# A change to a kernel

A Trainium2 kernel in raw Bass. Each change is traced through the code before it is run; then its result is given, and at the end why.

## The inputs

From the reference program:

~~~python
D_MODEL = 1024
BATCH = 1
SEQ = 256
DEPTH = 2
GRID_W = 64
CTX_LEN = 256
N_Q_HEADS = 8
N_KV_HEADS = 2
HEAD_DIM = 64
ATTN_WIDTH = N_Q_HEADS * HEAD_DIM
KV_WIDTH = N_KV_HEADS * HEAD_DIM
Q_BLOCK = 128
ROPE_THETA = 10000.0
POOL_WINDOWS = (2, 4, 8, 16)
N_POOL_GROUPS = 4
POOL_GROUP_DIM = 128
POOL_WIDTH = N_POOL_GROUPS * POOL_GROUP_DIM
MIX_IN_WIDTH = ATTN_WIDTH + 2 * KV_WIDTH + POOL_WIDTH
MIX_OUT_WIDTH = ATTN_WIDTH + POOL_WIDTH
CONV_WIDTH = D_MODEL
CONV_K = 3
N_EXPERTS = 16
EXPERT_FF = 1024
CAPACITY_FACTOR = 2
NORM_EPS = 1e-6
DEEPNORM_ALPHA = (2 * DEPTH) ** 0.25
DEEPNORM_BETA = (8 * DEPTH) ** -0.25
H_A = 8
NOPE = 64
ROPE_D = 32
V_A = 64
Q_LORA = 256
KV_LORA = 128
W_A = H_A * V_A
H_B = 8
HD_B = 64
W_B = H_B * HD_B
H_C = 8
HD_C = 64
W_C = H_C * HD_C
DECAY_LORA = 64
AAA_LORA = 64
MV_LORA = 32
SHIFT_COLS = 3 * W_C + DECAY_LORA + AAA_LORA
RWKV_DECAY_SCALE = 0.606531
GN_EPS = 64e-5
EPS = 1e-6
NEG_INF = -1e30
IN_COLS = sum(IN_SIZES)
def setup_inputs(seed=0):
    out = dict(first_inputs(seed))
    for name, value in second_inputs(seed + 1).items():
        if name != "x":
            out[name + "_2"] = value
    return out
def setup_inputs(seed=0):
    import zlib
    import numpy as np
    out = dict(_drawn_inputs(seed))
    spreads = {}
    factors = {'ctx': 8.0,
     'c_ctx': 3.175,
     'b_mod': 5.926,
     'q_norm_g': 8.0,
     'k_norm_g': 8.0,
     'pool_scale': 8.0,
     'mla_qa_g_2': 8.0,
     'mla_kva_g_2': 8.0,
     'mla_q_g_2': 8.0,
     'mla_knope_g_2': 8.0,
     'mla_krope_g_2': 8.0,
     'fox_q_g_2': 8.0,
     'fox_k_g_2': 8.0,
     'rwkv_k_k_2': 4.613,
     'rwkv_lnx_g_2': 6.202,
     'rwkv_lnx_b_2': 6.457}
    for name, (base, spread) in spreads.items():
        noise = np.random.default_rng([zlib.crc32(name.encode()), seed]).standard_normal(out[name].shape)
        drawn = base * np.exp(spread * noise) if base else spread * noise
        out[name] = __import__('jax').numpy.asarray(drawn.astype(out[name].dtype))
    for name, factor in factors.items():
        out[name] = (out[name] * factor).astype(out[name].dtype)
    return out
~~~

## The kernel

This version passes the check below. Parts that the changes do not touch are left out, as marked.

~~~python
from contextlib import ExitStack
import numpy as np
import concourse.bass as bass
from concourse import mybir
F32 = mybir.dt.float32
U32 = mybir.dt.uint32
ALU = mybir.AluOpType
ACT = mybir.ActivationFunctionType
AX_X = mybir.AxisListType.X
P = 128
T = 256
TT = T // P
D = 1024
KD = D // P
# ... lines 15 to 18 left out
HALF = 512
# ... lines 20 to 31 left out
LEVELS = 6
# ... lines 33 to 40 left out
BRANCHES = (2, 0, 1)
# ... lines 42 to 53 left out
    parts, at = [], {}
# ... lines 55 to 64 left out
    parts, at = [], {}
# ... lines 66 to 87 left out
    parts, at = [], {}
# ... lines 89 to 108 left out
    parts, at = [], {}
# ... lines 110 to 124 left out
    parts, at = [], {}
# ... lines 126 to 160 left out
    def up(self, *key):
        self.value += 1
        self.marks[key] = self.value
        return self.handle, 1
    def again(self, *key):
        return self.handle, 1
    def at(self, *key):
        return self.handle, self.marks.get(key, 1)
# ... lines 169 to 177 left out
MOD_GROUPS = {"front": [(0, j) for j in range(4)],
# ... lines 179 to 186 left out
MOD_BEHIND = (("early", 0, 1), ("early", 1, 2), ("late", 0, 2), ("late", 2, 4), ("late", 4, 6), ("late", 6, 6))
# ... lines 188 to 201 left out
    def modulation(group, first=0, end=None):
# ... lines 203 to 252 left out
def two_block_program(nc, w, out, cum_rows, marks, order):
# ... lines 254 to 259 left out
    for n, (key, _) in enumerate(order):
# ... lines 261 to 271 left out
        before = latest.get(place[n])
# ... lines 273 to 276 left out
    for key, shape in order:
# ... lines 278 to 284 left out
    with ExitStack() as ctx:
        def sb(name, cols, dt=F32):
            return ctx.enter_context(nc.sbuf_tensor(name, [P, cols], dt))
# ... lines 288 to 299 left out
        ps_t = ctx.enter_context(nc.psum_tensor("ps", [P, 8 * HALF], F32))
        def bank(b, n=HALF):
            return ps_t[:, b * HALF:b * HALF + n]
# ... lines 303 to 311 left out
        class Scratch:
            def __init__(self, at=0):
                self.top = at
            def take(self, cols, *dims):
                v = arena[:, self.top:self.top + cols]
                self.top += cols
                assert self.top <= ARENA, self.top
                if len(dims) == 1:
                    v = v.rearrange("p (a n) -> p a n", a=dims[0])
                if len(dims) == 2:
                    v = v.rearrange("p (a b n) -> p a b n", a=dims[0], b=dims[1])
                if len(dims) == 3:
                    v = v.rearrange("p (a b c n) -> p a b c n", a=dims[0], b=dims[1], c=dims[2])
                return v
        signals = {}
        def S(name):
            if name not in signals:
                handle = ctx.enter_context(nc.semaphore(name))
                signals[name] = Signal(handle, marks.setdefault(name, {}))
            return signals[name]
        landed = [ctx.enter_context(nc.semaphore(f"weights_landed{s}")) for s in range(WIDE + 2)]
        used = ctx.enter_context(nc.semaphore("weights_used"))
# ... lines 334 to 343 left out
        def slot(key, *dims):
            k, n = view[key] or (EG, D)
            return room(number[key], k * n).rearrange("p (k n) -> p k n", k=k)
        def has_landed(key):
            n = number[key]
            return landed[place[n]], arrived[n]
        def consumed(key):
            return used, number[key] + 1
# ... lines 352 to 359 left out
        m0.update(prob=sc.take(1024, 2), prob_t=sc.take(1024, 2), stat=sc.take(64))
# ... lines 361 to 363 left out
        m0.update(ut=sc.take(2048, KD), uc=sc.take(2048, KD))
        m0.update(sq=sc.take(512), sd=sc.take(512), xn=sc.take(512), t1=sc.take(512), t2=sc.take(512))
# ... lines 366 to 375 left out
        ff.update(wk=Scratch().take(256), chosen=Scratch(256).take(256), rank=Scratch(512).take(256), ut=Scratch(4096).take(2048, KD))
# ... lines 377 to 408 left out
        s2 = dict(ht=sc.take(2048, KD), oc=sc.take(1024, 4))
        low = sc.top
        s2.update(rkv=sc.take(3072, 3, 4), wal=sc.take(256))
        raw0 = sc.top
        s2.update(raw=sc.take(2 * 4 * 257, 2, 4), diff=sc.take(1024, 4), vd=sc.take(256), nu=sc.take(1024, 4))
        v_first = gate_t[:, 0:1024].rearrange("p (j t) -> p j t", j=4)
        merged = ln_t[:, :].rearrange("p (k t) -> p k t", k=KD)
# ... lines 416 to 419 left out
        for n in ("lw", "L", "a", "kk", "kmod", "eLm", "eN", "eH", "tmp"):
            rw[n] = sc.take(512)
        sg = Scratch(x0)
        rw.update(gb=sg.take(1024, 4, 2), gk=sg.take(1024, 4, 2))
        rw.update(eL=sc.take(512), kr=sc.take(1024, 2, 2, 2))
        b0 = sc.top
        rw.update(bt=sc.take(512, 2), kt=sc.take(512, 2), bh=sc.take(512, 2), kh=sc.take(512, 2), bonus=sc.take(512))
        rw.update(inv=sc.take(1024, 2, 2, 4))
        g0 = sc.top
        rw.update(prod=sc.take(512, 2, 4), lev0=sc.take(512, 4, 2), wk=sc.take(1024, 4, 2), v_tok=sc.take(512, 4, 2),
                  bh_tok=sc.take(512, 4, 2), kh_tok=sc.take(512, 4, 2), y=sc.take(512, 2), z=sc.take(512, 2),
                  odd=sc.take(256, 2, 2), even=sc.take(384, 3, 2), state=sc.take(256, 2, 2))
        rw["gh"] = Scratch(g0).take(1024, 4, 2)
        rw["lev1"] = Scratch(b0).take(512, 4, 2)
# ... lines 434 to 436 left out
        keep = Scratch(21760)
        oa, gates_kept = keep.take(1024, 4), keep.take(2048, KD)
        pairs = [(jj, tt) for tt in range(2) for jj in range(2)]
        sc = Scratch(low)
        at2 = dict(oa=oa, ob=gate_t[:, D:2 * D].rearrange("p (j t) -> p j t", j=4), cq=sc.take(512, 2), ckv=sc.take(256),
                   q=sc.take(2048, 8), k=sc.take(2048, 8), v=sc.take(1024, TT), fq=sc.take(1024, 4), fk=sc.take(1024, 4),
                   fv=sc.take(1024, TT))
        at2_sq = sc.top
        at2.update(sq=sc.take(1024, 2), sd=sc.take(1024, 2))
        ff_at = sc.top
        at2.update(xn=sc.take(512), t1=sc.take(512), t2=sc.take(512), score=sc.take(768, 2), prob=sc.take(768, 2),
                   prob_t=sc.take(768, 2), stat=sc.take(64))
        tk = dict(lat=at2["prob_t"].rearrange("p a n -> p (a n)").rearrange("p (a n) -> p a n", a=TT),
                  q=[at2[n].rearrange("p a n -> p (a n)").rearrange("p (h n) -> p h n", h=H2) for n in ("score", "prob")],
                  k=[x.rearrange("p (h n) -> p h n", h=H2) for x in (at2["prob_t"].rearrange("p a n -> p (a n)"), Scratch(ff_at).take(768))],
                  fq=[at2["sd"][:, a] for a in range(TT)], fk=[sc.take(512), Scratch(ff_at + 768).take(512)],
                  sq=at2["sq"].rearrange("p a n -> p (a n)"), ss=sc.take(64, 8), lat_ss=sc.take(8), gate=sc.take(48, 3),
                  t1=Scratch(at2_sq + 768).take(256, H2), t2=Scratch(ff_at + 1280).take(256, H2), rows=at2["cq"][0:16, 0, 0:P])
        at2["cum"] = Scratch(at2_sq).take(2048, TT * H2)
        at2["decay"] = Scratch(ff_at).take(1536, 2, 2)
        at2["mt"] = at2["t2"]
        merge_late = sc.take(3072, 12)
        assert sc.top <= 21760, sc.top
        late = at2["fk"].rearrange("p j t -> p (j t)")
# ... lines 461 to 466 stand in the diff
            if b == 2:
                return merge_late[:, 2 * i:2 * i + 2]
            if i >= 2:
                return merge_late[:, 4 + 2 * i:6 + 2 * i]
            return tab2[:, n_second + i * 2 * T:n_second + (i + 1) * 2 * T].rearrange("p (j t) -> p j t", j=2)
        def merge_done(l, b, i):
            if b == 0:
                return S("fill_act").at(l, 6 + i)
            if b == 1 and i < 2:
                return S("fill_act").at(l, 10 + i)
            return S("weave_act").at(l, 6 + i if b == 2 else 8 + i)
        def fill_jobs(l):
            jobs = [(("in", l, "gate_c"), i, s2["oc"][:, 2 * i:2 * i + 2]) for i in range(2)]
# ... lines 480 to 501 left out
        def made_in(name, a):
            if name == "q":
                o = 0 if a else 4 * HALF
                return ps_t[:, o:o + 768].rearrange("p (h n) -> p h n", h=H2)
# ... lines 506 to 521 left out
        def _(sp):
            n = 0
            while n < len(order):
                key, shape = order[n]
                if occupant[n] is not None:
                    sp.wait_ge(used, occupant[n] + 1)
                elif n >= widened:
                    sp.wait_ge(*consumed(("mix_in", 2)))
                    sp.wait_ge(*S("norm_dve").at("out", ("first", 2)))
                if key[0] == "expert":
                    _, layer, s = key
                    src = w["experts"][layer][s // (3 * KD), s % (3 * KD)]
                    if place[n] == HALVED:
                        sp.wait_ge(*S("post_pool").at("h", layer, 1))
                        for i, part in enumerate(halves_of(n)):
                            sp.dma_start(part, src[:, i * 2 * D:(i + 1) * 2 * D]).then_inc(landed[HALVED], 16)
                    else:
                        if place[n] == WHOLE:
                            sp.wait_ge(*S("post_act").at("centered", layer))
                        sp.dma_start(room(n, EG * D), src).then_inc(landed[place[n]], 16)
# ... lines 542 to 554 left out
            for a in range(TT):
                sp.wait_ge(*S("second_dve").at("residual", 1, a))
# ... lines 557 to 559 left out
        def _(act):
# ... lines 561 to 566 left out
            def mod_part(l, j):
                if (l, j) != mod_unit((l, j))[-1]:
                    return
                act.wait_ge(*consumed(("mod", l, j)))
                if mod_before((l, j), 2):
                    act.wait_ge(*S("mod_pe").at("fold", *mod_before((l, j), 2)))
                A(parts[mod_half((l, j))], bank(mod_bank((l, j))), ACT.Copy).then_inc(*S("mod_act").up("part", l, j))
            def turned(name, dst, a, scale, bias):
                act.wait_ge(*S("turn_pe").at(name, a, 0))
                for k in range(4):
                    src = bank(4 + 2 * a)[:, k * P:(k + 1) * P]
                    if bias is None:
                        A(dst[:, k, a * P:(a + 1) * P], src, ACT.Copy, scale=scale(k)).then_inc(*S("turn_act").up(name, a, k))
# ... lines 580 to 593 left out
            def pool_mean(g):
                act.wait_ge(*S("pool_pe").at("mean", g))
                A(m0["pooled"][:, g], bank(6 + g % 2, T), ACT.Copy).then_inc(*S("pool_act").up("mean", g))
            def attention0():
# ... lines 598 to 602 left out
                for w_ in range(10):
# ... lines 604 to 622 left out
                    if 1 <= w_ <= 8:
                        for hh in range(2):
# ... lines 625 to 628 left out
                            A(m0["prob_t"][:, hh], bank((6, 3)[hh]), ACT.Copy).then_inc(*Sa.up("prob_t", 0, v))
# ... lines 630 to 644 left out
            def router_norm(l):
# ... lines 646 to 653 left out
                for a, half in ((0, 0), (0, 1), (1, 0)):
                    act.wait_ge(*Sp.at("turned", l, a, half))
                    A(ff["ut"][:, 4 * half:4 * half + 4, a * P:(a + 1) * P], bank(4 + 2 * a + half).rearrange("p (k n) -> p k n", k=4),
                      ACT.Copy).then_inc(*S("route_act").up("ut", l, a, half))
                deviation(1)
            def ffn(l):
# ... lines 660 to 670 left out
                with act.Fori(0, NG) as g:
# ... lines 672 to 675 left out
                    act.wait_ge(used, g * (3 * KD) + (base + KD))
                    A(ff["hg"], ps_t[:, 0:2 * HALF], ACT.Silu).then_inc(*Sx.up("silu"))
# ... lines 678 to 682 left out
            def layer_norm(l, a):
# ... lines 684 to 686 left out
                act.wait_ge(*(S("second_dve").at("residual", l - 1, a) if l else S("post_dve").at("h", 1, 1, a)))
# ... lines 688 to 692 left out
            def layer_turn(l, a):
                turned(f"sec{l}", s2["ht"], a, lambda k: PC(f"norm_g{l}", k), None)
            def second(l):
                Sa, Sp, Sv = S("second_act"), S("second_pe"), S("second_dve")
                if l:
                    for a in range(TT):
                        layer_norm(l, a)
                        layer_turn(l, a)
                else:
                    layer_turn(l, 1)
                for n in range(4):
                    act.wait_ge(*consumed(("in", l, "rkv", n) if n < 3 else ("in", l, "lora")))
# ... lines 705 to 707 left out
                    if n < 3:
                        src = ps_t[:, 2 * n * HALF:(2 * n + 2) * HALF].rearrange("p (j t) -> p j t", j=4)
                        A(s2["raw"][:, n % 2, :, 1:257], src, ACT.Copy).then_inc(*Sa.up("raw", l, n))
                    else:
                        A(s2["raw"][:, 1, 0, 1:257], bank(6, T), ACT.Copy).then_inc(*Sa.up("raw", l, n))
                nc.scalar.preload_act_table_set("sigmoid_and_others")
                act.wait_ge(*Sv.at("mixed", l, 3))
                A(s2["wal"][0:64], s2["wal"][0:64], ACT.Tanh).then_inc(*Sa.up("tanh", l))
                if l:
                    act.wait_ge(*Sp.at("v_down"))
                    A(s2["vd"][0:32], bank(2, T)[0:32], ACT.Copy).then_inc(*Sa.up("v_down"))
                    for j in range(4):
                        act.wait_ge(*Sp.at("v_up"))
                        A(s2["nu"][:, j], bank(4 + j // 2)[:, j % 2 * T:j % 2 * T + T], ACT.Sigmoid, bias=PC("v0", j)
                          ).then_inc(*Sa.up("nu", j))
# ... lines 723 to 728 stand in the diff
                src = bank(fill_bank(n)).rearrange("p (j t) -> p j t", j=2)
                if key[2] == "merge":
                    A(dst, src, ACT.Tanh, scale=0.5).then_inc(*S("fill_act").up(l, n))
                else:
                    A(dst, src, ACT.Silu).then_inc(*S("fill_act").up(l, n))
            def recurrence(l, p):
                Sa, Sp, Sv, So = S("rwkv_act"), S("rwkv_pe"), S("rwkv_dve"), S("rwkv_pool")
                K = (l, p)
                def filled(point):
# ... lines 738 to 766 left out
                A(rw["ga"], bank(3)[:, T:2 * T].rearrange("p (r n) -> p r n", r=4), ACT.Copy).then_inc(*Sa.up("ga", *K))
                for i, (n, c) in enumerate((("v_tok", 0), ("bh_tok", 0), ("kh_tok", 0), ("wk", 64))):
                    act.wait_ge(*Sp.at("tok", *K, i))
                    A(rw[n][:, :, :, c:c + 64], bank(4 + i % 2).rearrange("p (r h c) -> p r h c", r=4, h=2), ACT.Copy
# ... lines 771 to 779 left out
                A(rw["wk"][:, :, :, 0:64], bank(4).rearrange("p (r h n) -> p r h n", r=4, h=2), ACT.Copy).then_inc(*Sa.up("w1", *K))
# ... lines 781 to 783 left out
                for c in range(2):
                    A(rw["y"].rearrange("p j (a c t) -> p c (j a) t", a=2, c=2)[:, c], bank(c, T).rearrange("p (r t) -> p r t", r=4),
                      ACT.Copy).then_inc(*Sa.up("y0", *K, c))
                act.wait_ge(*Sp.at("carried", *K, 0))
                A(rw["even"], bank(5, 384).rearrange("p (x j n) -> p x j n", x=3, j=2), ACT.Copy).then_inc(*Sa.up("even", *K))
                act.wait_ge(*Sp.at("carried", *K, 1))
                A(rw["odd"], bank(4, 256).rearrange("p (x j n) -> p x j n", x=2, j=2), ACT.Copy).then_inc(*Sa.up("odd", *K))
# ... lines 791 to 802 left out
            def attention_parts(l):
# ... lines 804 to 808 left out
                def latent(a):
                    act.wait_ge(*(consumed(("in", l, "latent")) if a else Tp.at("latent", l)))
# ... lines 811 to 815 left out
                def square(name, a):
# ... lines 817 to 823 left out
                    src = made_in(name, a)
                    A(squares_of(name, a).rearrange("p (h n) -> p h n", h=H2), src, ACT.Square).then_inc(*Ta.up("square", l, *u))
# ... lines 826 to 828 left out
                def evacuate(name, a):
                    act.wait_ge(*Tp.at("turned", l, name, a))
                    if name in "qk":
                        A(at2[name][0:96, 0:4, a * P:(a + 1) * P], bank(turned_in(name, a, 0))[0:96].rearrange("p (j t) -> p j t", j=4),
                          ACT.Copy, scale=PC(f"m{name}_g{l}", 0, 96)).then_inc(*Ta.up("out", l, name, a))
                    else:
                        A(at2[name][:, :, a * P:(a + 1) * P], bank(turned_in(name, a, 0)).rearrange("p (j t) -> p j t", j=4),
                          ACT.Copy, scale=PC(f"{name}_g{l}")).then_inc(*Ta.up("out", l, name, a))
# ... lines 837 to 851 left out
                for j in range(2):
                    A(at2["cq"][:, j], bank(2)[:, j * T:(j + 1) * T], ACT.Copy, scale=PC(f"qa_g{l}", j)).then_inc(*Ta.up("cq", l, j))
# ... lines 854 to 884 left out
            def weave_out(l, n):
                key, i, dst = weave_jobs(l)[n]
                act.wait_ge(*(consumed(key) if i else S("weave_pe").at(l, n)))
# ... lines 888 to 890 left out
                else:
                    A(dst, bank(fill_bank(n)), ACT.Copy).then_inc(*S("weave_act").up(l, n))
# ... lines 893 to 895 left out
            def attention2(l):
# ... lines 897 to 899 left out
                for w_ in range(9):
                    woven(l, POINTS + 2 * w_)
                    if w_ >= 1:
                        v = w_ - 1
                        for hh in range(2):
# ... lines 905 to 907 left out
                            A(at2["prob_t"][:, hh], bank(4 + hh, 384), ACT.Copy).then_inc(*Sa.up("prob_t", 1, l, v, hh))
# ... lines 909 to 939 left out
            for j in range(8):
                act.wait_ge(*consumed(("conv_in", 2 + j // 4)))
# ... lines 942 to 953 left out
        def _(pe):
# ... lines 955 to 1088 left out
            def attention0():
# ... lines 1090 to 1093 left out
                wg = small_t[:, 0:512].rearrange("p (g d) -> p g d", g=4)
# ... lines 1095 to 1193 left out
            def mixer1():
# ... lines 1195 to 1197 left out
                first = ("conv_in", 2)
# ... lines 1199 to 1207 left out
                for n, j in enumerate((2, 4, 3, 5, 0, 1)):
# ... lines 1209 to 1227 left out
                    group, first, end = MOD_BEHIND[n]
# ... lines 1229 to 1316 left out
            def second(l):
                Sa, Sp, Sv = S("second_act"), S("second_pe"), S("second_dve")
                ht = s2["ht"]
                first = ("in", l, "rkv", 0)
# ... lines 1321 to 1399 left out
            def recurrence(l, p, lora, ht, filler):
# ... lines 1401 to 1444 left out
                src = (lambda tt, jj: s2["rkv"][:, 2, 2 * p + jj, tt * P:(tt + 1) * P],
# ... lines 1446 to 1540 left out
                def chunk(c, x, carry):
                    tt, rows = c // 2, halves[c % 2]
                    for r, (jj, tt_) in enumerate(pairs):
                        if tt_ != tt:
                            continue
                        for hh in range(2):
                            o = (2 * x + jj) * 64
                            dst = bank(4 if c % 2 else 5)[halves[hh], o:o + 64]
# ... lines 1549 to 1560 left out
                def latent(a):
                    key = ("in", l, "latent")
                    if a == 0:
                        pe.wait_ge(*has_landed(key))
# ... lines 1565 to 1567 left out
                    if a:
                        mm.then_inc(used, 1)
# ... lines 1570 to 1604 left out
            def attention_parts(l):
# ... lines 1606 to 1635 left out
                pe.wait_ge(*has_landed(("ukv", l)))
                pe.wait_ge(*Tv.at("ckv", l))
                pe.wait_ge(*Ta.at("cq", l, 1))
# ... lines 1639 to 1641 left out
                pe.wait_ge(*has_landed(("uq", l)))
# ... lines 1643 to 1658 left out
                M(sums[:, 8:16], T2("until", second_at), tk["gate"][:, 2, 8:16], start=False, stop=True).then_inc(used, 1)
# ... lines 1660 to 1668 left out
                for a in range(TT):
                    mm = M(bank(2 + a), at2["ckv"][:, a * P:(a + 1) * P], wkv[:, :, 64:P], start=True, stop=True)
                    mm.then_inc(*((used, 1) if a else Sp.up("values", l)))
# ... lines 1672 to 1688 left out
                outs = (at2["oa"], at2["ob"], s2["oc"])
                for x, b in enumerate(BRANCHES):
                    key = ("proj", l, b)
                    pe.wait_ge(*has_landed(key))
                    pe.wait_ge(*(S("att_dve").at("value", 1, l, 7) if x else S("weave_act").at(l, 11)))
                    for i in range(KD):
                        if x == 2 and i % 2 == 0:
                            pe.wait_ge(*Sv.at("weighed", l, BRANCHES[0], i // 2))
                        mm = project(bank(4 * ((x + 1) % 2) + i // 2)[:, i % 2 * T:i % 2 * T + T],
                                     lambda k: slot(key)[:, k, i * P:(i + 1) * P], lambda k: outs[b][:, k], 4)
# ... lines 1699 to 1720 stand in the diff
                    n = (a + 1) * P
                    return M(bank(hh)[:, a * P:a * P + n], q[rows, j, a * P:(a + 1) * P], k[rows, j, 0:n], start=True, stop=True)
                for w_ in range(9):
                    if w_ < 8:
                        if w_:
                            pe.wait_ge(*Sv.at("score", 1, l, w_ - 1))
                        if w_ == 4:
                            pe.wait_ge(*S("tok_act").at("out", l, "fk", 1))
                        if w_ < 4:
# ... lines 1730 to 1778 left out
        def _(ve):
# ... lines 1780 to 1788 left out
            def mod_gate(l, j):
                if j % 6 == 4:
                    ve.wait_ge(*loaded(f"gate_bias{j // 6}", l + 1))
                ve.wait_ge(*(consumed(("mod", l, j)) if mod_place((l, j))[0] in MOD_KEPT else S("mod_pe").at("fold", l, j)))
                g = gate[:, j // 6, j % 2 * HALF:(j % 2 + 1) * HALF]
                V.tensor_tensor(g, bank(mod_row((l, j))), g, ALU.add).then_inc(*S("mod_dve").up("gate", l, j))
            def mod_sum(l, j):
                key = ("mod", l, j)
                part = parts[mod_half((l, j))]
                ve.wait_ge(*has_landed(key))
                before = mod_before((l, j), 2)
                ve.wait_ge(*(consumed(("mod",) + before) if mod_place(before)[0] in MOD_KEPT else S("mod_pe").at("fold", *before)))
                for k in range(KD):
# ... lines 1802 to 1806 left out
                    else:
                        V.tensor_scalar(part, slot(key)[:, k], scale, None, ALU.mult).then_inc(*S("mod_dve").up("sum", l, j, k))
            def mod_columns(l, group, *which):
                Sv = S("mod_dve")
                last = MOD_GROUPS[group][-1]
                ve.wait_ge(*(consumed(("mod",) + last) if group == "late" else S("mod_pe").at("fold", *last)))
# ... lines 1813 to 1818 left out
            def turned(name, dst, a, scale, bias):
                ve.wait_ge(*S("turn_pe").at(name, a, 1))
                for k in range(4, KD):
                    src = bank(5 + 2 * a)[:, k % 4 * P:k % 4 * P + P]
                    if bias is None:
                        V.tensor_scalar(dst[:, k, a * P:(a + 1) * P], src, scale(k), None, ALU.mult).then_inc(*S("turn_dve").up(name, a, k))
# ... lines 1825 to 1829 left out
            def norm(u, x, rows, n, gain, dst, bufs, rope=None, last_swap=None):
# ... lines 1831 to 1850 left out
                V.tensor_tensor(both(bufs["t1"][:, 0:m]), both(bufs["xn"][:, 0:m]), wide(rope[0]), ALU.mult
                                ).then_inc(*Sv.up("t1", u))
                ve.wait_ge(*Sp.at("swap", u))
                V.tensor_tensor(both(bufs["t2"][:, 0:m]), both(bank(7, m)), wide(rope[1]), ALU.mult
                                ).then_inc(*Sv.up("t2", u))
                ve.wait_ge(*Sv.at("t2", u))
                V.tensor_tensor(dst[0:rows, o:n], bufs["t1"][0:rows, 0:m], bufs["t2"][0:rows, 0:m], ALU.add
                                ).then_inc(*Sv.up("out", u))
            def mixer0():
# ... lines 1860 to 1862 left out
                for u in range(3):
                    if u == 2:
                        ve.wait_ge(*consumed(("mix_in", 1)))
# ... lines 1866 to 1870 left out
                ve.wait_ge(*consumed(("mix_in", 2)))
# ... lines 1872 to 2121 left out
            def layer_scale(l, a):
                ve.wait_ge(*S("second_act").at("root", l, a))
                V.tensor_scalar(xn_tok[:, a], h[:, a], at2["stat"][:, 44 + a:45 + a], None, ALU.mult
                                ).then_inc(*S("second_dve").up("normed", l, a))
            def layer_turn(l, a):
                turned(f"sec{l}", s2["ht"], a, lambda k: PC(f"norm_g{l}", k), None)
            def second(l):
# ... lines 2129 to 2135 left out
                for n in range(4):
# ... lines 2137 to 2143 left out
                    for j in range(tiles):
                        dst = s2["rkv"][:, n, j] if n < 3 else s2["wal"]
# ... lines 2146 to 2163 left out
            def recurrence(l, p):
# ... lines 2165 to 2169 left out
                def mul(dst, a, b, *key):
                    V.tensor_tensor(dst, a, b, ALU.mult).then_inc(*Sv.up(*key))
# ... lines 2172 to 2189 left out
                V.tensor_tensor(rw["eLm"], rw["L"], rw["lw"], ALU.subtract).then_inc(*Sv.up("before", *K))
                V.tensor_tensor(rw["eH"].rearrange("p (c t) -> p c t", c=8), chunks[:, :, CH - 1:CH].to_broadcast([P, 8, CH]), chunks,
                                ALU.subtract).then_inc(*Sv.up("exponents", *K))
# ... lines 2193 to 2235 left out
                for n in range(1, LEVELS):
                    for hh in range(2):
                        ve.wait_ge(*Sp.at("inv", *K, n, hh))
                        first, end = (1 - hh, 2 - hh) if n == LEVELS - 1 else (0, 2)
# ... lines 2240 to 2242 left out
                        V.tensor_tensor(m, m, change, ALU.subtract).then_inc(*Sv.up("inv", *K, n, hh))
# ... lines 2244 to 2287 left out
            def attention_parts(l):
# ... lines 2289 to 2316 left out
                def scale(name, a):
                    n = 96 if name == "q" else 64
                    ve.wait_ge(*Ta.at("root", l, name, a))
                    dst = tk[name][a][:, :, 0:n] if name in "qk" else made_in(name, a)
# ... lines 2321 to 2325 left out
                def rope(a):
                    x, t1, t2 = tk["q"][a], tk["t1"], tk["t2"]
                    over = lambda ap, n: ap.unsqueeze(1).to_broadcast([P, H2, n])
                    ve.wait_ge(*Tv.at("plain", l, "q", a))
                    V.tensor_tensor(t1, x[:, :, 64:96], over(straight(0, a), 32), ALU.mult).then_inc(*Tv.up("straight", l, a))
# ... lines 2331 to 2334 left out
                    V.tensor_tensor(x[:, :, 64:96], t1, t2, ALU.add).then_inc(*Tv.up("roped", l, a))
# ... lines 2336 to 2351 left out
                V.scalar_tensor_tensor(out=tk["gate"][:, 2], in0=tk["gate"][:, 0], scalar=0.0, in1=tk["gate"][:, 1], op0=ALU.min,
                                       op1=ALU.subtract).then_inc(*Tv.up("log_f", l))
# ... lines 2354 to 2365 left out
                ve.wait_ge(*consumed(("uq", l)))
# ... lines 2367 to 2374 left out
                for a in range(TT):
                    ve.wait_ge(*(consumed(("ukv", l)) if a else Sp.at("values", l)))
# ... lines 2377 to 2385 left out
                for x, b in enumerate(BRANCHES):
                    for i in range(4):
                        ve.wait_ge(*(Sp.at("proj", l, b, i) if i < 3 else consumed(("proj", l, b))))
                        ve.wait_ge(*merge_done(l, b, i))
                        m2 = merged[:, 2 * i:2 * i + 2].rearrange("p j t -> p (j t)")
                        dst = at2["mt"] if x else m2
                        if x and 4 * x + i >= 5:
                            y = 4 * x + i - 1
                            ve.wait_ge(*Sv.at("merged", l, BRANCHES[y // 4], y % 4))
                        V.scalar_tensor_tensor(out=dst, in0=merge_gate(b, i).rearrange("p j t -> p (j t)"), scalar=1.0,
                                               in1=bank(4 * ((x + 1) % 2) + i), op0=ALU.add, op1=ALU.mult).then_inc(*Sv.up("weighed", l, b, i))
# ... lines 2397 to 2410 stand in the diff
                K = (1, l)
                causal = T2("causal", second_at).unsqueeze(1).to_broadcast([P, 2, 384])
                for w_ in range(10):
                    if 1 <= w_ <= 8:
                        v = w_ - 1
                        c = 8 + 4 * (v % 2)
                        ve.wait_ge(*Sa.at("exp", *K, v, 1, 1))
                        V.reciprocal(st[:, 20:24], st[:, c:c + 4]).then_inc(*Sv.up("inverse", *K, v))
# ... lines 2419 to 2424 left out
                    if w_ < 8:
# ... lines 2426 to 2429 left out
                        V.scalar_tensor_tensor(out=at2["score"], in0=ps_t[:, 0:2 * HALF].rearrange("p (h n) -> p h n", h=2)[:, :, 0:384],
# ... lines 2431 to 2477 left out
        def _(po):
            G = nc.gpsimd
            def gate_bias(l, i):
                m = (2, 5)[i]
                if l:
                    po.wait_ge(*(S("post_dve").at("sum", 0, 1, 1, 1) if i else S("post_dve").at("weighed", 0, 0, 1, 1)))
                po.dma_start(gate[:, i], w["b_mod"][l:l + 1, m * D:(m + 1) * D].to_broadcast([P, D])
                             ).then_inc(loaded(f"gate_bias{i}")[0], 16)
            def ln_params(l, part, last):
                if last is not None:
                    po.wait_ge(*last)
                for i, n in enumerate(("ln_mix_g", "ln_mix_b") if part == 0 else ("ln_ffn_g", "ln_ffn_b")):
                    po.dma_start(ln[:, i], w[n][l:l + 1, :].to_broadcast([P, D])).then_inc(loaded("ln")[0], 16)
            def router_norm(l):
                So = S("post_pool")
                po.wait_ge(*loaded("ln", 4 * l + 2))
                po.wait_ge(*S("post_act").at("centered", l))
                G.tensor_tensor(h[:, 1], h[:, 1], ln[:, 0], ALU.mult).then_inc(*So.up("gained", l))
                po.wait_ge(*So.at("gained", l))
                G.tensor_tensor(h[:, 1], h[:, 1], ln[:, 1], ALU.add).then_inc(*So.up("h", l, 1))
            def router(l):
                if l:
                    po.wait_ge(*S("route_dve").at("w", 0, 1))
                po.dma_start(small_t[:, 512:640], w["w_router"][l]).then_inc(loaded("router")[0], 16)
            def lora_weights(l):
                for dst, src in ((small_t[:, 0:512], w["rwkv_lora"][l]),
                                 (small_t[:, 512:640], w["rwkv_v_down_2"]),
                                 (small_t[0:32, 640:1152], w["rwkv_v_up_2"][0])):
                    po.dma_start(dst, src).then_inc(loaded("small2")[0], 16)
            def decays(l):
                Sv, Sd = S("att_dve"), S("decay_pool")
                po.wait_ge(*S("tok_dve").at("rows", l))
                po.dma_start(cum_rows[l], tk["rows"]).then_inc(loaded("cum_rows")[0], 16)
                if l == 0:
                    lora_weights(1)
                po.wait_ge(*loaded("cum_rows", l + 1))
                po.wait_ge(*S("tok_dve").at("sum", l, "fk", 1))
                po.wait_ge(*S("tok_pe").at("turned", l, "fk", 1))
                po.dma_start(at2["cum"], cum_rows[l:l + 1].to_broadcast([P, TT * H2, P])).then_inc(loaded("cum")[0], 16)
                po.wait_ge(*loaded("cum", l + 1))
                cum = at2["cum"].rearrange("p (a h) n -> p h a n", a=TT)
                causal = T2("causal", second_at).unsqueeze(1).to_broadcast([P, 2, 384])
                for j in range(4):
                    if j >= 2:
                        po.wait_ge(*Sv.at("score", 1, l, 2 + j))
                    for hh in range(2):
                        for a, o, n in ((0, 0, P), (1, P, 2 * P)):
                            x = 24 + a * H2 + 2 * j + hh
                            G.tensor_scalar(at2["decay"][:, j % 2, hh, o:o + n].rearrange("p (a t) -> p a t", t=P),
                                            cum[:, 2 * j + hh, 0:a + 1], at2["stat"][:, x:x + 1], None, ALU.subtract
                                            ).then_inc(*Sd.up("part", l, j, hh, a))
                    po.wait_ge(*Sd.at("part", l, j, 1, 1))
                    G.tensor_tensor(at2["decay"][:, j % 2], at2["decay"][:, j % 2], causal, ALU.add).then_inc(*Sd.up("decay", l, j))
            def second(l):
                Sv, So = S("second_dve"), S("second_pool")
                if l == 0:
                    po.wait_ge(*consumed(("expert", 1, HALVED)))
                    po.dma_start(tab2[:, 0:n_second], w["tables_second"]).then_inc(loaded("tables_second")[0], 16)
                    po.wait_ge(*S("route_dve").at("w", 1, 1))
                    lora_weights(0)
                for p in range(2):
# ... lines 2539 to 2541 left out
                    po.wait_ge(*Ra.at("eH", *K))
                    po.wait_ge(*Rv.at("b", *K))
                    G.tensor_tensor(flat(rw["bh"]), rw["a"], rw["eH"], ALU.mult).then_inc(*Ro.up("hats", *K, 0))
                    G.tensor_tensor(flat(rw["kh"]), rw["kmod"], rw["eH"], ALU.mult).then_inc(*Ro.up("hats", *K, 1))
                    for n in range(1, LEVELS):
                        if n == 1:
                            po.wait_ge(*Rv.at("gb", *K))
                            po.wait_ge(*Rp.at("gram_k", *K))
                            po.wait_ge(*Ra.at("ga", *K))
                        if n >= 3:
                            po.wait_ge(*Rp.at("step", *K, n - 2, 1))
                        level = lambda name: T2(f"{name}{n}", second_at).unsqueeze(1).to_broadcast([P, 4, 64])
                        G.tensor_tensor(rw[f"lev{n % 2}"][:, :, 0], rw["gb"][:, :, 0, 0:64], level("level"), ALU.mult
                                        ).then_inc(*Ro.up("level", *K, n, 0))
                        G.tensor_tensor(rw[f"lev{n % 2}"][:, :, 1], rw["ga"], level("level_t"), ALU.mult
                                        ).then_inc(*Ro.up("level", *K, n))
                po.wait_ge(*S("rwkv_dve").at("o", l, 1))
                for x, name in enumerate(("q", "k")):
                    for c, (table, kind) in enumerate((("cos", "straight"), ("sin", "crossed"))):
                        G.tensor_tensor(tk["rope"][:, x, c], T2(table, second_at).rearrange("p (a n) -> p a n", a=TT),
# ... lines 2562 to 2567 stand in the diff
            po.wait_ge(*consumed(("mod", 0, 7)))
            ln_params(0, 0, S("pool_pe").at("out", 3))
            router(0)
            gate_bias(1, 0)
            router_norm(0)
            ln_params(0, 1, consumed(("expert", 0, HALVED)))
            gate_bias(1, 1)
            ln_params(1, 0, S("post_dve").at("h", 0, 1, 1))
            router(1)
            router_norm(1)
            ln_params(1, 1, consumed(("expert", 1, HALVED)))
            second(0)
            second(1)
def host_arrays(inp):
# ... lines 2582 to 2590 left out
    wide = dict(inp)
# ... lines 2592 to 2619 left out
~~~

## The check

Each version is built for the chip and then run in the instruction-level simulator with its race detector on. The run must end, and the outputs must be finite and agree with the reference within bounds. A version can fail by a data race, a semaphore race, a deadlock, NaN or inf, wrong values, a read of memory that it has not written, or a refusal by the build. The simulator fills memory that was never written with NaN and refuses most reads of bytes that still belong to an earlier tile.

## Change 1, to the kernel above

~~~diff
--- before.py
+++ after.py
@@ -461,6 +461,14 @@
         tk["rope"] = late[:, 0:256].rearrange("p (x c a n) -> p x c a n", x=2, c=2, a=TT)
         tk["kr"] = late[:, 256:320].rearrange("p (a n) -> p a n", a=TT)
         assert n_second + 1024 <= tab2.shape[1]
+        by_k = lambda name: at2[name].rearrange("p h n -> p (h n)")
+        wg = dict(x=by_k("k").rearrange("p (k n) -> p k n", k=4), s=by_k("q").rearrange("p (i k n) -> p i k n", i=4, k=4),
+                  e=at2["v"][:, 0], u=at2["v"][:, 1], w=at2["cq"].rearrange("p a n -> p (a n)"))
+        def blocks_of(l):
+            low, high = slot(("out", l, 0)), slot(("out", l, 1))
+            return low[:, 0:4], high[:, 0:4], low[:, 4:8], high[:, 4:8]
+        def quarter(i, j):
+            return merged[:, 4 * j:4 * j + 4, i * P:(i + 1) * P]
         def merge_gate(b, i):
             if b == 0:
                 return gates_kept[:, 2 * i:2 * i + 2]
@@ -723,6 +731,8 @@
                 for p in range(2):
                     recurrence(l, p)
                 attention_parts(l)
+                act.wait_ge(*S("quarter_pe").at("p1", l))
+                A(wg["e"], bank(0), ACT.Copy).then_inc(*S("quarter_act").up("e", l))
             def fill_out(l, n):
                 key, i, dst = fill_jobs(l)[n]
                 act.wait_ge(*(consumed(key) if i else S("fill_pe").at(l, n)))
@@ -1699,22 +1709,32 @@
                         if i % 2 and i < KD - 1:
                             mm.then_inc(*Sp.up("proj", l, b, i // 2))
                     mm.then_inc(used, 1)
+                last = BRANCHES[2]
+                Wp, Wv, Wa, Wo = S("quarter_pe"), S("quarter_dve"), S("quarter_act"), S("quarter_pool")
+                b11, b12, b21, b22 = blocks_of(l)
+                def quarters(b, lhs, rhs, first, stop):
+                    for k in range(4):
+                        mm = M(bank(b), lhs[:, k], rhs[:, k], start=first and k == 0, stop=stop and k == 3)
+                    return mm
                 for j in range(2):
                     pe.wait_ge(*has_landed(("out", l, j)))
-                last = BRANCHES[2]
-                for a in range(TT):
-                    for j in range(2):
-                        key = ("out", l, j)
-                        for k in range(KD):
-                            if a == 0 and j == 0 and k % 2 == 0:
-                                pe.wait_ge(*Sv.at("merged", l, last, k // 2))
-                            if a == 0 and k == 0:
-                                pe.wait_ge(*Sv.at("merged", l, last, j))
-                            mm = M(bank(2 * a + j), merged[:, k, a * P:(a + 1) * P], slot(key)[:, k], start=k == 0, stop=k == KD - 1)
-                        if a:
-                            mm.then_inc(used, 1)
-                        else:
-                            mm.then_inc(*Sp.up("out", l, j))
+                pe.wait_ge(*Sv.at("merged", l, last, 1))
+                quarters(0, quarter(0, 0), b11, True, True).then_inc(*Wp.up("p1", l))
+                pe.wait_ge(*Wv.at("s1", l))
+                pe.wait_ge(*Wo.at("t1", l))
+                quarters(2, wg["s"][:, 0], b12, True, True).then_inc(*Wp.up("p5", l))
+                pe.wait_ge(*Sv.at("merged", l, last, 3))
+                quarters(6, quarter(0, 1), b21, True, True).then_inc(*Wp.up("p2", l))
+                pe.wait_ge(*Wv.at("s2", l))
+                pe.wait_ge(*Wo.at("t2", l))
+                quarters(1, wg["s"][:, 1], wg["x"], True, True).then_inc(*Wp.up("p6", l))
+                pe.wait_ge(*Wv.at("s4", l))
+                quarters(4, wg["s"][:, 3], b22, True, True).then_inc(*Wp.up("p3", l))
+                pe.wait_ge(*Wv.at("s3", l))
+                pe.wait_ge(*Wo.at("t3", l))
+                quarters(3, wg["s"][:, 2], b11, True, True).then_inc(*Wp.up("p7", l))
+                pe.wait_ge(*Wo.at("t4", l))
+                quarters(5, quarter(1, 1), b21, True, True).then_inc(used, 2)
             def attention2(l, weaver):
                 Sa, Sp, Sv = S("att_act"), S("att_pe"), S("att_dve")
                 def score(hh, a, q, k, rows, j):
@@ -2397,14 +2417,49 @@
                         ve.wait_ge(*Sv.at("weighed", l, b, i))
                         if x:
                             V.tensor_tensor(m2, m2, at2["mt"], ALU.add).then_inc(*Sv.up("merged", l, b, i))
-                for a in range(TT):
-                    ve.wait_ge(*(consumed(("out", l, 1)) if a else Sp.at("out", l, 1)))
-                    V.scalar_tensor_tensor(out=h[:, a], in0=ps_t[:, 2 * a * HALF:(2 * a + 2) * HALF], scalar=0.5, in1=h[:, a],
-                                           op0=ALU.mult, op1=ALU.add).then_inc(*Sv.up("residual", l, a))
-                    if l == 0:
-                        layer_scale(1, a)
-                        if a == 0:
-                            layer_turn(1, 0)
+                Wp, Wv, Wa = S("quarter_pe"), S("quarter_dve"), S("quarter_act")
+                s1, s2_, s3, s4 = (wg["s"][:, i] for i in range(4))
+                e, u, w_ = wg["e"], wg["u"], wg["w"]
+                ve.wait_ge(*Sv.at("merged", l, BRANCHES[2], 3))
+                V.tensor_tensor(s1, quarter(1, 0), quarter(1, 1), ALU.add).then_inc(*Wv.up("s1", l))
+                V.tensor_tensor(s3, quarter(0, 0), quarter(1, 0), ALU.subtract).then_inc(*Wv.up("s3", l))
+                ve.wait_ge(*Wv.at("s1", l))
+                V.tensor_tensor(s2_, s1, quarter(0, 0), ALU.subtract).then_inc(*Wv.up("s2", l))
+                ve.wait_ge(*Wv.at("s2", l))
+                V.tensor_tensor(s4, quarter(0, 1), s2_, ALU.subtract).then_inc(*Wv.up("s4", l))
+                def onto(a, j, src, *key):
+                    dst = h[:, a, j * HALF:(j + 1) * HALF]
+                    return V.scalar_tensor_tensor(out=dst, in0=src, scalar=0.5, in1=dst, op0=ALU.mult, op1=ALU.add)
+                ve.wait_ge(*Wp.at("p1", l))
+                onto(0, 0, bank(0)).then_inc(*Wv.up("h00", l))
+                ve.wait_ge(*Wp.at("p2", l))
+                ve.wait_ge(*Wv.at("h00", l))
+                onto(0, 0, bank(6)).then_inc(*Wv.up("h00b", l))
+                ve.wait_ge(*Wp.at("p6", l))
+                ve.wait_ge(*Wa.at("e", l))
+                V.tensor_tensor(u, e, bank(1), ALU.add).then_inc(*Wv.up("u", l))
+                ve.wait_ge(*Wv.at("u", l))
+                V.tensor_tensor(w_, u, bank(2), ALU.add).then_inc(*Wv.up("w", l))
+                ve.wait_ge(*Wv.at("w", l))
+                onto(0, 1, w_).then_inc(*Wv.up("h01", l))
+                ve.wait_ge(*Wp.at("p3", l))
+                ve.wait_ge(*Wv.at("h01", l))
+                onto(0, 1, bank(4)).then_inc(*Sv.up("residual", l, 0))
+                onto(1, 1, w_).then_inc(*Wv.up("h11", l))
+                onto(1, 0, u).then_inc(*Wv.up("h10", l))
+                if l == 0:
+                    layer_scale(1, 0)
+                ve.wait_ge(*Wp.at("p7", l))
+                ve.wait_ge(*Wv.at("h10", l))
+                onto(1, 1, bank(3)).then_inc(*Wv.up("h11b", l))
+                onto(1, 0, bank(3)).then_inc(*Wv.up("h10b", l))
+                if l == 0:
+                    layer_turn(1, 0)
+                ve.wait_ge(*consumed(("out", l, 1)))
+                ve.wait_ge(*Wv.at("h10b", l))
+                onto(1, 0, bank(5)).then_inc(*Sv.up("residual", l, 1))
+                if l == 0:
+                    layer_scale(1, 1)
             def attention2(l):
                 Sa, Sp, Sv = S("att_act"), S("att_pe"), S("att_dve")
                 st = at2["stat"]
@@ -2562,6 +2617,18 @@
                                         T2(f"{name}_{kind}{l}", second_at).unsqueeze(1).to_broadcast([P, TT, 32]), ALU.mult
                                         ).then_inc(*S("rope_pool").up("rope", l, x, c))
                 decays(l)
+                Wp, Wo = S("quarter_pe"), S("quarter_pool")
+                b11, b12, b21, b22 = blocks_of(l)
+                for j in range(2):
+                    po.wait_ge(*has_landed(("out", l, j)))
+                G.tensor_tensor(b12, b12, b11, ALU.subtract).then_inc(*Wo.up("t1", l))
+                po.wait_ge(*Wo.at("t1", l))
+                G.tensor_tensor(wg["x"], b22, b12, ALU.subtract).then_inc(*Wo.up("t2", l))
+                po.wait_ge(*Wo.at("t2", l))
+                po.wait_ge(*Wp.at("p1", l))
+                G.tensor_tensor(b11, wg["x"], b11, ALU.subtract).then_inc(*Wo.up("t3", l))
+                po.wait_ge(*Wp.at("p2", l))
+                G.tensor_tensor(b21, b21, wg["x"], ALU.subtract).then_inc(*Wo.up("t4", l))
             po.wait_ge(*consumed(("mod", 0, 3)))
             gate_bias(0, 0)
             gate_bias(0, 1)
~~~

### Trace

1. The diff in order.
 - Setup: `wg` aliases `at2["k"]` as `x` (4 x 512), `at2["q"]` as `s` (4 x 4 x 128), `at2["v"]` as `e` and `u`, and `at2["cq"]` as `w`. `blocks_of` splits the two `out` slots; `quarter(i, j)` splits `merged`.
 - ACT: waits `p1`, copies bank 0 to `e`.
 - PE: 16 matmuls on banks 0 to 3 become seven products on banks 0, 2, 6, 1, 4, 3, 5; `used` rises by 2 once.
 - DVE: sums s1 to s4, then accumulations into `h`; `layer_scale` and `layer_turn` are re-placed among them.
 - Pool: t1 to t4 after `decays(l)`, in place in the weight slots and in `x`.

2. Is the algebra right? b11 and b21 are the two k halves of column half 0, and b12 and b22 those of column half 1. Pool gives T1 = B12-B11, x = B22-T1 = T2, b11 = x-B11 = B22-B12 = T3, b21 = B21-T2 = -T4. DVE gives S1 = A21+A22, S3 = A11-A21, S2 = S1-A11, S4 = A12-S2. Then C11 = P1+P2; u = P1+P6; w = u+P5; C12 = w+P3; C22 = w+P7; C21 = u+P7+A22(-T4). These match the 2x2 product, and the 0.5 is applied to each addend. The formulas hold.

3. Does Pool's write of `x` hit keys still being read? Pool's last printed wait on DVE before that write is for `score` 5 (j=3, value 2+j). The decay buffer for j is reused after score window 2+j, so decayed windows are 4 to 7, and PE waits for `fk` at `w_ == 4`. Windows 0 to 3 use `q`/`k`. PE matmuls complete in program order, and DVE's score 5 follows PE's window 5, so window 3's reads of `k` are over. The write of `x` is ordered. `s` is written after `merged(last, 3)`, later still.

4. `e` and `u` lie in `v`. PE reads values in attention before P1; ACT writes `e` after `p1`. `w` lies in `cq`, whose projection is long consumed. All are written before read: DVE waits `e`, then `u`, then `w`.

5. Weight slots. Pool waits for both landings before t1. PE waits t1 before P5, t2 before P6, t3 before P7, t4 before P4. Pool's overwrite of b11 waits `p1`, and of b21 waits `p2`; b22 is never altered. SP refills only through `used`, raised after P4. Ordered. The total of `used` stays the same. The Trainium skill's overview lists compute increments of 1; the printed lines do not show whether the builder takes 2, so no verdict rests on it.

6. PSUM before the first products. The last projection (x=2) used banks 4 to 7; x=1 used 0 to 3. P1 into bank 0 and P5 into bank 2 wait `merged(last, 1)`, which follows all x=1 reads on DVE. P2 in bank 6 waits `merged(last, 3)`, which covers banks 4 to 7. Each product begins with `start=True` in its own bank, so no group clears another's bits.

7. Bank 0 has two readers: ACT's copy to `e` and DVE's `onto(0, 0, bank(0))` both wait only for `p1`. Nothing orders them. The Trainium skill's PSUM page counts two engines reading one bank and quadrant at once as a collision. In time, DVE must first finish merges 2 and 3 and four sums, while ACT is free at `p1`, so overlap is unlikely. Whether the detector objects to two unordered reads is not shown. This is a possible fault.

8. Who else uses banks 4 and 5 in layer 0's tail? Both `turned` functions tell: ACT reads `bank(4 + 2 * a)`, DVE reads `bank(5 + 2 * a)`. For `layer_turn(1, 0)`, a=0, the transposes lie in banks 4 and 5. P3 now lies in bank 4 and P4 in bank 5. Bank 4: `onto(0, 1, bank(4))` gives `residual(0, 0)`, on which ACT's norm and so the scaling depend, before the turn's data exists. Closed for bank 4.

9. Bank 5, DVE order for l=0: `layer_scale(1, 0)`, P7 accumulations, `layer_turn(1, 0)`, wait `consumed(("out", 0, 1))`, `onto(1, 0, bank(5))`. The turn waits `turn_pe` for ("sec1", 0, 1). PE's order is P3, P7, P4 into bank 5, end of this part, then the layer 1 transposes of a=0. P4 is therefore written first, the transpose overwrites bank 5 second, DVE evacuates the transpose, and only then does `onto` read bank 5. It reads four 128-column transposed blocks of the normalised `h[:, 0]`, not P4.

10. Could a hidden PE wait hold the transpose back until bank 5 is read? That would need `residual(0, 1)`, which DVE raises after passing `layer_turn(1, 0)`, hence a deadlock. But the earlier code also ran `layer_turn(1, 0)` on DVE before `residual(0, 1)` and passed, so PE's transpose for a=0 did not wait for it; the diff adds no PE wait there. The transpose runs, and the stale-bank read follows.

11. Would this be a race? P4 and the transpose are both PE writes in order; DVE's late read is ordered after the transpose by the `turn_pe` wait. PE's next write of bank 5 is the third rkv product, needing the a=1 part of `ht`, hence `residual(0, 1)`. No unordered pair arises. Bank 5 holds finite fp32 values, so no NaN.

12. The size of the error: `h[:, 1, 0:512]` after layer 0 lacks 0.5 x P4 and gains half of unrelated normalised values of order one, over a quarter of the residual; layer 1 and the output carry it. For l=1 no turn intervenes, so that layer is right in itself.

13. Ranking: the overwritten P4 in bank 5 follows on every schedule. The shared read of bank 0 is met earlier but only possibly counts. The forecast is finite, wrong outputs, with a PSUM conflict report as the lesser chance.

Verdict before the run: it gives wrong values (chance of passing: 4 in 100).

### Result

The version failed with a data race.

~~~text
PsumBankConflict: PSUM bank conflict (core 0): DVE READ(ps) and the earlier Activation READ(ps) both use PSUM bank 0, partitions 0-31, and nothing orders them: the earlier instruction is Activation instruction #366 and engine DVE is only synchronized with Activation instructions through #365.
Prior Instruction I-1338 : ACT Activation wait:S[quarter_pe]>=1 out=[dt.float32@arena_set+7936:[[24832, 128], [1, 512]]] in=[dt.float32@ps_set:[[4096, 128], [1, 512]], 0, 1, 0] func=ActivationFunctionType.Copy  update:S[quarter_act]++1
Current Instruction I-10214 : DVE TensorScalarPtr wait:S[quarter_pe]>=1 out=[dt.float32@h_set:[[2048, 128], [1, 512]]] in=[dt.float32@ps_set:[[4096, 128], [1, 512]], 0.5, dt.float32@h_set:[[2048, 128], [1, 512]]] op0=AluOpType.mult reverse0=False op1=AluOpType.add reverse1=False apply_transpose=False is_tensor_scalar_addr=False is_scalar_tensor_tensor=True is_tensor_tensor_scan=False negate_second_output=False  update:S[quarter_dve]++1
~~~

## Trying a fix

Step 7 found this: Activation #366 (I-1338) and DVE I-10214 both read bank 0 after `quarter_pe` 1, with DVE synchronized only through #365. DVE must wait for `e`. Step 9's overwritten P4 also needs mending; bank 7 escapes the a=0 turn.

~~~diff
--- before.py
+++ after.py
@@ -1735,5 +1735,5 @@
                 quarters(3, wg["s"][:, 2], b11, True, True).then_inc(*Wp.up("p7", l))
                 pe.wait_ge(*Wo.at("t4", l))
-                quarters(5, quarter(1, 1), b21, True, True).then_inc(used, 2)
+                quarters(7, quarter(1, 1), b21, True, True).then_inc(used, 2)
             def attention2(l, weaver):
                 Sa, Sp, Sv = S("att_act"), S("att_pe"), S("att_dve")
@@ -2432,4 +2432,5 @@
                     return V.scalar_tensor_tensor(out=dst, in0=src, scalar=0.5, in1=dst, op0=ALU.mult, op1=ALU.add)
                 ve.wait_ge(*Wp.at("p1", l))
+                ve.wait_ge(*Wa.at("e", l))
                 onto(0, 0, bank(0)).then_inc(*Wv.up("h00", l))
                 ve.wait_ge(*Wp.at("p2", l))
@@ -2458,5 +2459,5 @@
                 ve.wait_ge(*consumed(("out", l, 1)))
                 ve.wait_ge(*Wv.at("h10b", l))
-                onto(1, 0, bank(5)).then_inc(*Sv.up("residual", l, 1))
+                onto(1, 0, bank(7)).then_inc(*Sv.up("residual", l, 1))
                 if l == 0:
                     layer_scale(1, 1)
~~~

The wait orders the two bank 0 readers, and ACT's copy needs only `p1`, so no cycle arises. Bank 7 is free after `merged(last, 3)`; its a=1 transpose likely waits for data behind `residual(0, 1)`. Semaphore counts stay unchanged. The main risk is that left-out normalisation lines use scratch over `wg`, whose tiles now live longer. A pass is likely. Chance of passing: 76 in 100.

The patched version failed with a data race.

~~~text
RaceCondition: Single-core race (core 0)
WRITE(arena) without proper synchronization with prior op READ(arena) which is PE instruction #4251, but this WRITE is only synchronized with PE instructions through #4250.
Prior Instruction I-6790 :  PE Matmult wait:S[quarter_pool]>=3 out=[dt.float32@ps_set+1536:[[4096, 128], [1, 512]]] in=[dt.float32@ring_set+8192:[[16384, 128], [1, 512]], dt.float32@arena_set+4864:[[24832, 128], [1, 128]]] start_tensor_calc=True stop_tensor_calc=False tile_size=(128, 128) tile_position=(0, 0) 
Current Instruction I-1341 : ACT Activation wait:S[second_dve]>=45 out=[dt.float32@arena_set+4096:[[24832, 128], [1, 1024]], dt.float32@arena_set+17960:[[24832, 128], [1, 1]]] in=[dt.float32@h_set:[[2048, 128], [1, 1024]], 0, 1, 0] func=ActivationFunctionType.Square  update:S[second_act]++1
~~~

### A second try, on top of the first

The bank 0 conflict is gone; an arena race it hid now shows. PE #4251 (I-6790), waiting for `quarter_pool` 3, is the first matmul of P7. It reads `s[:, 2]` at arena 4864, since `e` at 7936 puts `k` at 5888 and `q` at 3840. Activation I-1341 squares `h[:, 0]` into 4096 to 5119 after `second_dve` 45, likely `residual(0, 0)`, knowing PE only through #4250. The change raises that residual after P3, before P7 has read `s`. A repair can put P7 before `residual(0, 0)`. Doing so on DVE also orders `layer_scale(1, 0)`, whose `xn_tok` place is left out. Waiting there for `t4` also puts Pool's last read of `x`, at 5888 to 7935, before that signal, in case the reuse reaches it.

~~~diff
--- before.py
+++ after.py
@@ -2446,4 +2446,6 @@
                 ve.wait_ge(*Wp.at("p3", l))
                 ve.wait_ge(*Wv.at("h01", l))
+                ve.wait_ge(*Wp.at("p7", l))
+                ve.wait_ge(*S("quarter_pool").at("t4", l))
                 onto(0, 1, bank(4)).then_inc(*Sv.up("residual", l, 0))
                 onto(1, 1, w_).then_inc(*Wv.up("h11", l))
~~~

With P7 and `t4` finished before `residual(0, 0)`, no PE or Pool read of the borrowed `q` and `k` remains when layer 1 starts reusing scratch. P7 and `t4` need only earlier sums, `p1` and `p2`, so no deadlock arises, and no count changes. P4 still reads `merged` and a weight slot, as the older a=1 products did. Left-out lines for bank 7 or value bounds remain the lesser risk. Chance of passing: 84 in 100.

The patched version passed the check.

The pass confirms that both reported races are closed. It does not isolate the bank 7 hunk or the `t4` wait, which rests on a guess at `xn_tok`'s place in left-out lines. The patched version was not run on a chip. Layer 1's first norm now waits for P7 and `t4` of layer 0. The same two waits also run in layer 1, where the only printed wait for `residual(1, a)` is SP's and no later norm follows. Moving `s` off arena 4096 to 5119 would close the reported overlap without the P7 wait, but whether it also clears `xn_tok` rests on left-out lines. "P7 and `t4` need only earlier sums, `p1` and `p2`" is false: Pool also waits `has_landed(("out", l, j))`.

## Why change 1 failed

The Trainium skill's PSUM page decides the first fault: a ScalarE read beside a VectorE read of one bank and quadrant is a collision. Before the change the `out` products were read on DVE alone, so no order between readers was needed.

The second fault is one of lifetime: scratch lent to a new operand may be reused only after its last reader. `residual` used to release the norm while the remaining `out` products read `merged` and the weight slots. Once P7 read `s`, the same signal no longer covered every reader of the scratch.

A chip could be harmed by the first fault. DVE usually has merges and four sums to finish first, but P1 also waits `has_landed(("out", l, j))`. If those weights land late, `p1` can release both readers together, and the PSUM page reports status 1004 and mostly wrong data for colliding reads. That timing is not run.

The trace in hindsight. Step 7 found the exact pair, then left it open with "Whether the detector objects to two unordered reads is not shown". The result reports this PSUM bank conflict as a data race. Step 7 also argued from likely timing, ignoring P1's wait for the `out` weights. Step 13 then ranked the pair as only possible, although the missing order exists on every schedule and comes before P4 in the program.

Steps 3 and 4 checked that the borrowed `q`, `k`, `v` and `cq` were free to be written, but not who writes them while the new operands are still read. The first try's run shows that gap for `s`. Its forecast had named the risk.

Steps 8 to 12 followed another suspicion: `layer_turn(1, 0)` uses bank 5 before `onto(1, 0, bank(5))`. No run tested it, because P4 was already in bank 7 when the check got past bank 0. The patched version passes with P4 there, which fits the suspicion without proving it.

Step 1 miscounted the removed block: 2 x 2 x 8 is 32 matmuls, not 16; the new one has 7 x 4 = 28.

To carry over. When a change gives one PSUM bank a second reader on another engine, look for a wait between the two readers themselves; a shared wait on the producing matmul does not order them, and ScalarE and VectorE reads of one bank and quadrant can collide. When it borrows scratch, check also that the next user waits for the last new reader.
